# A change to a kernel

A Trainium2 kernel in raw Bass. Each change is traced through the code before it is run; then its result is given, and at the end why.

## The inputs

From the reference program:

~~~python
D_MODEL = 1024
BATCH = 1
SEQ = 1024
DEPTH = 1
MEM_LEN = 256
EPS = 1e-6
CONV_WIDTH = 3
A_WIDTH = D_MODEL // 2
HEAD_DIM = 64
ATTN_WIDTH = D_MODEL // 2
N_Q_HEADS = ATTN_WIDTH // HEAD_DIM
N_KV_HEADS = N_Q_HEADS // 4
KV_WIDTH = N_KV_HEADS * HEAD_DIM
WINDOW = 128
BLOCK = 128
ROPE_THETA = 500000.0
ROT_DIM = HEAD_DIM // 4
MEM_HEADS = 4
MEM_HEAD_DIM = D_MODEL // 8
MEM_WIDTH = MEM_HEADS * MEM_HEAD_DIM
N_BRANCHES = 3
IN_SIZES = (A_WIDTH, A_WIDTH, A_WIDTH, A_WIDTH,
            ATTN_WIDTH, KV_WIDTH, KV_WIDTH, ATTN_WIDTH,
            MEM_WIDTH, MEM_WIDTH,
            N_BRANCHES * D_MODEL)
IN_WIDTH = sum(IN_SIZES)
kernel_name = "hybrid_gated_conv_swa_memxattn_block"
_drawn_inputs = setup_inputs
def setup_inputs(seed: int = 0) -> dict:
    key = jax.random.key(seed)
    ks = jax.random.split(key, 14)
    f32 = jnp.float32
    nrm = lambda k, shape, fan_in: jax.random.normal(k, shape, f32) * (fan_in ** -0.5)
    gain = lambda k, shape: 1.0 + 0.05 * jax.random.normal(k, shape, f32)
    return {
        "x": jax.random.normal(ks[0], (BATCH, SEQ, D_MODEL), f32),
        "mem": jax.random.normal(ks[1], (BATCH, MEM_LEN, D_MODEL), f32),
        "g_pre": gain(ks[2], (DEPTH, D_MODEL)),
        "w_in": nrm(ks[3], (DEPTH, D_MODEL, IN_WIDTH), D_MODEL),
        "w_conv": nrm(ks[4], (DEPTH, CONV_WIDTH, A_WIDTH), CONV_WIDTH),
        "attn_sink": 0.5 * jax.random.normal(ks[5], (DEPTH, N_Q_HEADS), f32),
        "g_mem": gain(ks[6], (DEPTH, D_MODEL)),
        "w_mem_kv": nrm(ks[7], (DEPTH, D_MODEL, 2 * MEM_WIDTH), D_MODEL),
        "w_up_a": nrm(ks[8], (DEPTH, A_WIDTH, D_MODEL), A_WIDTH),
        "w_up_b": nrm(ks[9], (DEPTH, ATTN_WIDTH, D_MODEL), ATTN_WIDTH),
        "w_up_m": nrm(ks[10], (DEPTH, MEM_WIDTH, D_MODEL), MEM_WIDTH),
        "w_out": nrm(ks[11], (DEPTH, D_MODEL, D_MODEL), D_MODEL),
        "g_post": gain(ks[12], (DEPTH, D_MODEL)),
    }
def setup_inputs(seed=0):
    import zlib
    import numpy as np
    out = dict(_drawn_inputs(seed))
    spreads = {}
    factors = {'attn_sink': 64.0, 'g_mem': 8.0, 'w_up_b': 5.012}
    for name, (base, spread) in spreads.items():
        noise = np.random.default_rng([zlib.crc32(name.encode()), seed]).standard_normal(out[name].shape)
        drawn = base * np.exp(spread * noise) if base else spread * noise
        out[name] = __import__('jax').numpy.asarray(drawn.astype(out[name].dtype))
    for name, factor in factors.items():
        out[name] = (out[name] * factor).astype(out[name].dtype)
    return out
~~~

## The kernel

This version passes the check below. Parts that the changes do not touch are left out, as marked.

~~~python
from contextlib import ExitStack, contextmanager
import numpy as np
import concourse.bass as bass
from concourse import mybir
P = 128
D = 1024
SEQ = 1024
KC = D // P
NB = SEQ // P
HALF = 512
AW = D // 2
AC = AW // P
HEAD = 64
GROUP = 4
HEADS = 8
MEM = 256
MHEADS = 4
WIN = 3 * P
EPS = 1e-6
ROPE_THETA = 500000.0
ROT = HEAD // 4
F32 = mybir.dt.float32
F32R = mybir.dt.float32r
ALU = mybir.AluOpType
ACT = mybir.ActivationFunctionType
AX = mybir.AxisListType
T_QKV = 0
T_CONV = T_QKV + 2 + AC
T_MA = T_CONV + 4 * AC
T_ZB = T_MA + 2 * KC
T_MQ = T_ZB + AC
T_MEM = T_MQ + AC
T_MB = T_MEM + 2 * MHEADS
T_ZM = T_MB + 2 * KC
T_MM = T_ZM + AC
T_OUT = T_MM + 2 * KC
# ... lines 37 to 43 left out
def await_count(eng, sem, count):
    if not (isinstance(count, int) and count == 0):
        eng.wait_ge(sem, count)
class Chain:
    def __init__(self, eng, sem):
        self.eng, self.sem, self.base, self.inside, self.turn = eng, sem, 0, 0, None
    def link(self, ins):
        self.inside += 1
        ins.then_inc(self.sem, 1)
        at = self.base + self.inside
        if self.turn is not None:
            i, first, per = self.turn
            at = (i - first) * per + at if first else i * per + at
        self.eng.wait_ge(self.sem, at)
    @contextmanager
    def loop(self, first, end, per):
        self.base, self.inside = self.base + self.inside, 0
        with self.eng.Fori(first, end) as i:
            self.turn = (i, first, per)
            yield i
        assert self.inside == per, (self.inside, per)
        self.base, self.inside, self.turn = self.base + per * (end - first), 0, None
def hybrid_layer(nc, x, mem, w8, wup, wmem, wout, g_pre, g_mem, g_post, w_conv, sink,
                 cos, sin, mask, ident_in, out):
    ctx = ExitStack()
    with ctx:
        def sb(name, shape, dt=F32):
            return ctx.enter_context(nc.sbuf_tensor(name, shape, dt))
        def psum(name, shape):
            return ctx.enter_context(nc.psum_tensor(name, shape, F32))
        def sem(name):
            return ctx.enter_context(nc.semaphore(name))
# ... lines 76 to 79 left out
        def two_names(name, shape):
            with nc.sbuf_tensor(name, shape, F32) as as_f32:
                pass
            return as_f32, sb(name + "_r", shape, F32R)
# ... lines 84 to 130 left out
        tout = area_a[:, TO0:TO0 + 2 * D].rearrange("p (b d) -> p b d", b=2)
        wo_hi = h_hi[:, :, :].rearrange("p k s -> p (k s)")
        wo_lo = h_lo[:, :, :].rearrange("p k s -> p (k s)")
        mb_hi = w_hi[:, :, :].rearrange("p b d -> p (b d)")
        mb_lo = w_lo[:, :, :].rearrange("p b d -> p (b d)")
        pm = psum("pm", [P, 2, SEQ])
        sa = psum("sa", [P, 3, HALF])
        pv = psum("pv", [P, HALF])
        x_landed = [sem(f"x_landed{b}") for b in range(NB)]
        ident_landed = sem("ident_landed")
        small_landed = sem("small_landed")
        st_cleared = sem("st_cleared")
        rope_landed = sem("rope_landed")
        mem_landed = sem("mem_landed")
        gpost_landed = sem("gpost_landed")
        wout_landed = [sem(f"wout_landed{n}") for n in range(2)]
        raw_landed = [sem(f"raw_landed{p}") for p in range(2)]
        xres_landed = [sem(f"xres_landed{p}") for p in range(2)]
        stored = [sem(f"stored{p}") for p in range(2)]
        ssq_act = sem("ssq_act")
        var_made, root_made, xs_made = sem("var_made"), sem("root_made"), sem("xs_made")
        x_turned, h_hi_made, h_made = sem("x_turned"), sem("h_hi_made"), sem("h_made")
        hi_made, lo_made = sem("hi_made"), sem("lo_made")
        tile_done = sem("tile_done")
        up_half_done = sem("up_half_done")
        drained = [sem(f"drained{p}") for p in range(2)]
        swapped, roped = sem("swapped"), sem("roped")
        v_turned, v_made = sem("v_turned"), sem("v_made")
        sig_made, y_made, y_hi_made, y_ready = sem("sig_made"), sem("y_made"), sem("y_hi_made"), sem("y_ready")
        k_split, k_doubled = sem("k_split"), sem("k_doubled")
        q_moved = sem("q_moved")
        q_staged, v_staged = sem("q_staged"), sem("v_staged")
        scored, masked, nm_ready, exped = sem("scored"), sem("masked"), sem("nm_ready"), sem("exped")
        p_ready, turned, pt_act, pt_dve = sem("p_ready"), sem("turned"), sem("pt_act"), sem("pt_dve")
        pv_done, o_taken = sem("pv_done"), sem("o_taken")
        memx_ready, mem_turned, mn_made = sem("memx_ready"), sem("mem_turned"), sem("mn_made")
        mq_staged, mscored, mnm_ready, mexped = sem("mq_staged"), sem("mscored"), sem("mnm_ready"), sem("mexped")
        mp_ready, mturned, merged_done = sem("mp_ready"), sem("mturned"), sem("merged_done")
        wo_hi_made, wo_lo_made = sem("wo_hi_made"), sem("wo_lo_made")
        mb_hi_made, mb_lo_made = sem("mb_hi_made"), sem("mb_lo_made")
        out_half_done = sem("out_half_done")
        sq_made, out_var, out_root, out_ready = sem("sq_made"), sem("out_var"), sem("out_root"), sem("out_ready")
        act_chain, dve_chain = sem("act_chain"), sem("dve_chain")
        block = ctx.enter_context(nc.Block())
        @block.sync
        def _(sp):
            for b in range(NB):
                sp.dma_start(area_m[:, b * D:(b + 1) * D], x[b * P:(b + 1) * P, :]).then_inc(x_landed[b], 16)
                if b == 1:
                    sp.dma_start(ident[:, :], ident_in).then_inc(ident_landed, 16)
                    sp.dma_start(gpre[:, :], g_pre).then_inc(ident_landed, 16)
                if b == 5:
                    sp.dma_start(raw[:, 0, :], w8[0]).then_inc(raw_landed[0], 16)
            sp.dma_start(raw[:, 1, :], w8[1]).then_inc(raw_landed[1], 16)
            for dst, src in ((gmem[:, :], g_mem), (wconv[:, :, :], w_conv), (sinkb[:, :], sink), (maskb[:, :], mask)):
                sp.dma_start(dst, src).then_inc(small_landed, 16)
            sp.wait_ge(x_turned, 8)
            sp.dma_start(cosb, cos).then_inc(rope_landed, 16)
            sp.dma_start(sinb, sin).then_inc(rope_landed, 16)
            with sp.Fori(1, T_MA // 2) as i:
                for p in range(2):
                    sp.wait_ge(lo_made, 2 * i + (p - 1))
                    sp.dma_start(raw[:, p, :], w8[2 * i + p]).then_inc(raw_landed[p], 16)
            def merge_loads(sp, i, t0, w8_0, up0):
                sp.wait_ge(lo_made, 2 * i + (t0 - 1))
                sp.dma_start(raw[:, 0, :], w8[i + w8_0]).then_inc(raw_landed[0], 16)
                sp.wait_ge(lo_made, 2 * i + t0)
                sp.dma_start(raw[:, 1, 0:AW], wup[i + up0]).then_inc(raw_landed[1], 16)
            with sp.Fori(0, KC) as i:
                merge_loads(sp, i, T_MA, T_MA, 0)
            n8 = T_MA + KC
            with sp.Fori(0, AC) as i:
                for p in range(2):
                    sp.wait_ge(lo_made, 2 * i + (T_ZB + p - 1))
                    sp.dma_start(raw[:, p, :], w8[2 * i + (n8 + p)]).then_inc(raw_landed[p], 16)
            n8 += 2 * AC
            sp.wait_ge(pv_done, 2 * NB)
            for b in range(2):
                sp.dma_start(memx[:, b, :], mem[b * P:(b + 1) * P, :]).then_inc(mem_landed, 16)
            with sp.Fori(0, MHEADS) as i:
                for p in range(2):
                    sp.wait_ge(lo_made, 2 * i + (T_MEM + p - 1))
                    sp.dma_start(raw[:, p, :], wmem[2 * i + p]).then_inc(raw_landed[p], 16)
            with sp.Fori(0, KC) as i:
                merge_loads(sp, i, T_MB, n8, KC)
            n8 += KC
            with sp.Fori(0, AC // 2) as i:
                for p in range(2):
                    sp.wait_ge(lo_made, 2 * i + (T_ZM + p - 1))
                    sp.dma_start(raw[:, p, :], w8[2 * i + (n8 + p)]).then_inc(raw_landed[p], 16)
            n8 += AC
            with sp.Fori(0, KC) as i:
                merge_loads(sp, i, T_MM, n8, 2 * KC)
            sp.wait_ge(y_ready, 3 * AC)
            for n in range(2):
                sp.dma_start(wout_raw[:, n * KC * HALF:(n + 1) * KC * HALF], wout[n]).then_inc(wout_landed[n], 16)
            sp.dma_start(gpostb, g_post).then_inc(gpost_landed, 16)
            sp.wait_ge(lo_made, T_OUT)
            for p in range(2):
                sp.dma_start(raw[:, p, :], x[p * P:(p + 1) * P, :]).then_inc(xres_landed[p], 16)
# ... lines 231 to 240 left out
                sp.dma_start(out[SEQ - P:SEQ, cols], tout[:, 1, cols]).then_inc(stored[1], 16)
            sp.wait_ge(stored[0], 16 * (NB // 2))
            sp.wait_ge(stored[1], 16 * (NB // 2 + 1))
        @block.gpsimd
        def _(pool):
            def low_part(p, nth, width=D):
                pool.wait_ge(hi_made, nth)
                nc.gpsimd.tensor_tensor(w_lo[:, p, 0:width], raw[:, p, 0:width], w_hi[:, p, 0:width].bitcast(F32),
                                        ALU.subtract).then_inc(lo_made, 1)
            low_part(0, 1)
            pool.wait_ge(x_turned, 8)
            nc.gpsimd.memset(q_swap, 0.0).then_inc(rope_landed, 16)
            low_part(1, 2)
            for t0, end, width in ((2, T_MA, D), (T_MA, T_ZB, AW), (T_ZB, T_MEM, D),
                                   (T_MB + 2, T_ZM, AW), (T_ZM, T_MM, D), (T_MM, T_OUT, AW)):
                if t0 == T_MB + 2:
                    pool.wait_ge(lo_made, t0)
                with pool.Fori(t0 // 2, end // 2) as i:
                    low_part(0, 2 * i + 1)
                    low_part(1, 2 * i + 2, width)
        @block.tensor
        def _(pe):
            def product(t_half, p, chunks, src_hi, src_lo, nth, first=0, last=None, ready=None):
                last = 2 * chunks if last is None else last
                if first == 0:
                    await_count(pe, drained[p], t_half)
                for step in range(first, last):
                    half, k = divmod(step, chunks)
                    if ready is not None:
                        ready(step)
                    if step == 0:
                        pe.wait_ge(hi_made, nth)
                        pe.wait_ge(lo_made, nth)
                    cols = slice(half * HALF, (half + 1) * HALF)
                    hi, lo = w_hi[:, p, k * P:(k + 1) * P], w_lo[:, p, k * P:(k + 1) * P]
                    pe.matmul(pm[:, p, cols], hi, src_hi[:, k, cols], start=(k == 0), stop=False)
                    pe.matmul(pm[:, p, cols], hi, src_lo[:, k, cols], start=False, stop=False)
                    mm = pe.matmul(pm[:, p, cols], lo, src_hi[:, k, cols], start=False, stop=(k == chunks - 1))
                    if step == 2 * chunks - 1:
                        mm.then_inc(tile_done, 1)
                    elif k == chunks - 1 and chunks == AC:
                        mm.then_inc(up_half_done, 1)
            def from_h(i, t0, q=0, first=0, last=None, ready=None):
                product((t0 + q) // 2 + i, q % 2, KC, h_hi, h_lo, 2 * i + (t0 + q + 1),
                        first, last, ready)
            def from_y(i, t0, first=0, last=None):
                product(t0 // 2 + i, 1, AC, y_hi, y_lo, 2 * i + (t0 + 2), first, last)
            spare = [sa[:, 0, :], sa[:, 1, :], sa[:, 2, :], pv[:, :]]
            def turn_x(n):
                half, k = divmod(n, KC)
                if k == 0:
                    pe.wait_ge(xs_made, 2 * half + 2)
                if n >= 4:
                    pe.wait_ge(h_made, n - 3)
                for b in range(4):
                    src = area_m[:, (4 * half + b) * D + k * P:(4 * half + b) * D + (k + 1) * P]
                    mm = pe.transpose(spare[n % 4][:, b * P:(b + 1) * P], src, ident[:, :])
                mm.then_inc(x_turned, 1)
            def turn_then_wait(step):
                if step % KC == 0:
                    for n in range(step, step + 4):
                        turn_x(n)
                elif step % KC <= 4:
                    turn_x(step + 3)
                pe.wait_ge(h_made, step + 1)
            pe.wait_ge(ident_landed, 32)
            for q in range(2 + AC):
                p = q % 2
                from_h(0, T_QKV, q, ready=turn_then_wait if q == 0 else None)
                if q == 2:
                    pe.wait_ge(drained[1], 1)
                    for n in range(2):
                        for b in range(4):
                            mm = pe.transpose(sa[:, n, b * P:(b + 1) * P],
                                              vT[:, (4 * n + b) * P:(4 * n + b + 1) * P], ident[:, :])
                        mm.then_inc(v_turned, 1)
            def conv_tile(j, q):
                product(2 * j + (T_CONV + q) // 2, q % 2, KC, h_hi, h_lo, 4 * j + (T_CONV + q + 1))
            with pe.Fori(0, AC - 1) as j:
                for q in range(4):
                    conv_tile(j, q)
            def scores(i, g, window):
                if g == 0:
                    pe.wait_ge(q_moved, 32 * i + 32)
                own = slice(g * HEAD, (g + 1) * HEAD)
                low = k_lo[own, window] if isinstance(window, slice) else k_lo_window[own, :]
                for h in range(GROUP):
                    b = h % 3
                    if h < 3:
                        await_count(pe, pt_dve, 2 * i + g)
                        await_count(pe, pt_act, 4 * i + 2 * g)
                        pe.wait_ge(v_made, 2)
                    else:
                        pe.wait_ge(masked, 8 * i + (4 * g + 1))
                    pe.matmul(sa[:, b, 0:WIN], q_stack[:, g, h, :], k_hi[g][:, window], start=True, stop=False)
                    pe.matmul(sa[:, b, 0:WIN], q_stack[own, g, h, :], low,
                              start=False, stop=True).then_inc(scored, 1)
            def turn_probs(i, g):
                pe.wait_ge(p_ready, 2 * i + (g + 1))
                for j, bank in enumerate((2, 0, 1)):
                    for h in range(GROUP):
                        mm = pe.transpose(sa[:, bank, h * P:(h + 1) * P], probs[:, h, j * P:(j + 1) * P], ident[:, :])
                    mm.then_inc(turned, 1)
            def values(i, g):
                if g == 0:
                    pe.wait_ge(v_staged, i + 1)
                    await_count(pe, o_taken, i)
                for j in range(3):
                    if j == 1:
                        pe.wait_ge(pt_dve, 2 * i + (g + 1))
                    else:
                        pe.wait_ge(pt_act, 4 * i + (2 * g + 1 + j // 2))
                    mm = pe.matmul(pv[:, :], vwin[:, j, g, :], probsT[:, j, :, :].rearrange("p h q -> p (h q)"),
                                   start=(g == 0 and j == 0), stop=(g == 1 and j == 2))
                mm.then_inc(pv_done, 1)
            def merge_a(i, window, first=False):
                if not first:
# ... lines 358 to 383 left out
            for q in range(AC):
                from_h(0, T_MQ, q)
                if q == 1:
                    pe.wait_ge(memx_ready, 1)
                    for n in range(4):
                        for kk in range(2):
                            for b in range(2):
                                k = 2 * n + kk
                                mm = pe.transpose(spare[n][:, kk * MEM + b * P:kk * MEM + (b + 1) * P],
                                                  memx[:, b, k * P:(k + 1) * P], ident[:, :])
                        mm.then_inc(mem_turned, 1)
            pe.wait_ge(mn_made, 4)
            parts = ((w_hi, mn_hi), (w_hi, mn_lo), (w_lo, mn_hi))
            for n in range(MHEADS):
# ... lines 398 to 400 left out
                for which, (w, m) in enumerate(parts):
                    if which == 2:
                        pe.wait_ge(lo_made, t + 1)
                    for k in range(KC):
                        mm = pe.matmul(pm[:, p, 0:MEM], w[:, p, k * P:(k + 1) * P], m[:, k, :],
                                       start=(which == 0 and k == 0), stop=(which == 2 and k == KC - 1))
                mm.then_inc(tile_done, 1)
            pe.wait_ge(drained[1], (T_MEM + MHEADS) // 2)
            for n in range(MHEADS):
                p, t = n % 2, T_MEM + MHEADS + n
                pe.wait_ge(hi_made, t + 1)
                for which, (w, m) in enumerate(parts):
                    if which == 2:
                        pe.wait_ge(lo_made, t + 1)
                    for kk in range(2):
                        for b in range(2):
                            mm = pe.matmul(pm[:, 1, b * HALF:(b + 1) * HALF], m[:, 2 * n + kk, b * P:(b + 1) * P],
                                           w[:, p, kk * AW:(kk + 1) * AW],
                                           start=(n == 0 and which == 0 and kk == 0),
                                           stop=(n == MHEADS - 1 and which == 2 and kk == 1))
                            if n < MHEADS - 1 and which == 0 and kk == 0 and b == 0:
                                mm.then_inc(drained[p], 1)
                mm.then_inc(tile_done, 1)
            with pe.Fori(0, KC) as i:
                from_h(i, T_MB, 0, 0, 3)
                pe.wait_ge(mq_staged, i + 1)
                pe.wait_ge(drained[1], (T_MEM + 8) // 2)
                for b in range(2):
                    pe.wait_ge(*((pt_act, i + 4 * NB), (pt_dve, i + 2 * NB))[b])
                    for h in range(2 * b, 2 * b + 2):
                        mm = pe.matmul(sa[:, b, (h % 2) * MEM:(h % 2 + 1) * MEM], mqz[:, h, :], mkT[:, h, :],
                                       start=True, stop=True)
                    mm.then_inc(mscored, 1)
                from_h(i, T_MB, 0, 3)
                pe.wait_ge(mp_ready, i + 1)
                for b in range(2):
                    for h in range(MHEADS):
                        mm = pe.transpose(sa[:, b, h * P:(h + 1) * P], mprobs[:, h, b * P:(b + 1) * P], ident[:, :])
                    mm.then_inc(mturned, 1)
                pe.wait_ge(y_ready, 2 * AC)
                from_y(i, T_MB, 0, 6)
# ... lines 442 to 444 left out
                for h in range(MHEADS):
                    for b in range(2):
                        mm = pe.matmul(pv[:, h * P:(h + 1) * P], mv[:, b, h * P:(h + 1) * P], mprobsT[:, b, h, :],
                                       start=(b == 0), stop=(b == 1))
                mm.then_inc(pv_done, 1)
                from_y(i, T_MB, 6)
            with pe.Fori(0, AC // 2) as i:
# ... lines 452 to 457 left out
            def out_block(i, p, first=False, last=False):
                b_no = 2 * i + p
                pe.wait_ge(drained[p], T_OUT // 2 + i)
                pe.wait_ge(mb_hi_made, b_no + 2)
                pe.wait_ge(mb_lo_made, b_no + 2)
                for half in range(2):
                    for k in range(KC):
                        if first:
                            pe.wait_ge(wo_lo_made, half * KC + k + 1)
                        n = half * KC + k
                        hi = mb_hi[:, (p * KC + k) * P:(p * KC + k + 1) * P]
                        lo = mb_lo[:, (p * KC + k) * P:(p * KC + k + 1) * P]
                        dst = pm[:, p, half * HALF:(half + 1) * HALF]
                        pe.matmul(dst, hi, wo_hi[:, n * HALF:(n + 1) * HALF], start=(k == 0), stop=False)
                        pe.matmul(dst, lo, wo_hi[:, n * HALF:(n + 1) * HALF], start=False, stop=False)
                        mm = pe.matmul(dst, hi, wo_lo[:, n * HALF:(n + 1) * HALF], start=False, stop=(k == KC - 1))
                    if half == 0 and last:
                        mm.then_inc(out_half_done, 1)
                mm.then_inc(tile_done, 1)
            out_block(0, 0, first=True)
            out_block(0, 1)
            with pe.Fori(1, NB // 2 - 1) as i:
                for p in range(2):
                    out_block(i, p)
            out_block(NB // 2 - 1, 0)
            out_block(NB // 2 - 1, 1, last=True)
        @block.scalar
        def _(act):
            def split_next(p, t_half, nth):
                act.wait_ge(raw_landed[p], 16 * t_half + 16)
                nc.scalar.activation(w_hi[:, p, :], raw[:, p, :], ACT.Copy).then_inc(hi_made, 1)
            def after_tile(t0, per, i, p):
                act.wait_ge(tile_done, per * i + (t0 + 1))
                split_next(p, (per // 2) * i + (t0 + 2) // 2, per * i + (t0 + 3))
            act.wait_ge(st_cleared, 1)
            nc.scalar.activation(st[:, 11, 0:1], st[:, 10, 0:1], ACT.Sqrt)
            def high_of_h(n):
                half, k = divmod(n, KC)
                bank = [sa[:, 0, :], sa[:, 1, :], sa[:, 2, :], pv[:, :]][n % 4]
                act.wait_ge(x_turned, n + 1)
                nc.scalar.activation(h_hi[:, k, half * HALF:(half + 1) * HALF], bank, ACT.Identity,
                                     scale=gpre[:, k:k + 1]).then_inc(h_hi_made, 1)
            def square_sum(b):
                act.wait_ge(x_landed[b], 16)
                nc.scalar.activation(area_a[:, b * D:(b + 1) * D], area_m[:, b * D:(b + 1) * D],
                                     ACT.Square, accum_out=st[:, 0, b:b + 1]).then_inc(ssq_act, 1)
            def roots(pair):
                cols = slice(2 * pair, 2 * pair + 2)
                act.wait_ge(var_made, pair + 1)
                nc.scalar.activation(st[:, 2, cols], st[:, 1, cols], ACT.Sqrt).then_inc(root_made, 1)
            for b in range(5):
                square_sum(b)
                if b in (1, 3):
                    roots(b // 2)
            act.wait_ge(ident_landed, 32)
            high_of_h(0)
            square_sum(5)
            for n in (1, 2):
                high_of_h(n)
            roots(2)
            split_next(0, 0, 1)
            for n in range(3, KC):
                high_of_h(n)
            for b in (6, 7):
                square_sum(b)
            roots(3)
            split_next(1, 0, 2)
            for n in range(KC, 2 * KC):
                high_of_h(n)
            act.wait_ge(h_made, 2 * KC)
            for q in range(2 + AC):
                p = q % 2
                act.wait_ge(tile_done, q + 1)
                if q == 1:
                    nc.scalar.copy(vT, pm[:, 1, :]).then_inc(drained[1], 1)
                else:
                    n = q if q == 0 else q - 1
                    if n:
                        act.wait_ge(roped, n)
                    else:
                        act.wait_ge(rope_landed, 48)
                    nc.scalar.copy(q_raw, pm[:, p, :]).then_inc(drained[p], 1)
                    act.wait_ge(drained[p], q // 2 + 1)
                    for row in (0, HEAD):
                        half_rot = ROT // 2
                        act.dma_start(q_swap[row:row + half_rot, :],
                                      q_raw[row + half_rot:row + ROT, :]).then_inc(swapped, 16)
                        act.dma_start(q_swap[row + half_rot:row + ROT, :],
                                      q_raw[row:row + half_rot, :]).then_inc(swapped, 16)
                split_next(p, (q + 2) // 2, q + 3)
                if q == 2:
                    for n in range(2):
                        act.wait_ge(v_turned, n + 1)
                        nc.scalar.copy(vtok[:, 4 * n:4 * n + 4, :],
                                       sa[:, n, :].rearrange("p (b d) -> p b d", b=4)).then_inc(v_made, 1)
                    act.wait_ge(k_split, 1)
                    for g in range(2):
                        own, other = slice(g * HEAD, (g + 1) * HEAD), slice((1 - g) * HEAD, (2 - g) * HEAD)
                        act.dma_start(k_hi_f32[g][other, :], k_hi_f32[g][own, :]).then_inc(k_doubled, 16)
            def conv_tiles(j):
                act.wait_ge(tile_done, 4 * j + (T_CONV + 1))
                act.wait_ge(drained[1], 2 * j + T_CONV // 2)
                nc.scalar.copy(conv_c, pm[:, 0, :]).then_inc(drained[0], 1)
                split_next(0, 2 * j + (T_CONV + 2) // 2, 4 * j + (T_CONV + 3))
                after_tile(T_CONV + 1, 4, j, 1)
                after_tile(T_CONV + 2, 4, j, 0)
            def conv_z(j):
                act.wait_ge(tile_done, 4 * j + (T_CONV + 4))
                act.wait_ge(drained[1], 2 * j + (T_CONV // 2 + 1))
                nc.scalar.activation(sig, pm[:, 1, :], ACT.Sigmoid).then_inc(sig_made, 1)
                split_next(1, 2 * j + (T_CONV + 5) // 2, 4 * j + (T_CONV + 6))
                act.wait_ge(y_made, j + 1)
                nc.scalar.activation(y_hi[:, j, :], sig, ACT.Copy).then_inc(y_hi_made, 1)
            with act.Fori(0, AC - 1) as j:
                conv_tiles(j)
                conv_z(j)
            def exps(i, g):
                act.wait_ge(nm_ready, 2 * i + (g + 1))
                nc.scalar.activation(st[:, 4, 4:8], st[:, 4, 0:4], ACT.Exp)
                for h in range(GROUP):
                    ins = nc.scalar.activation(probs[:, h, :], probs[:, h, :], ACT.Exp,
                                               bias=st[:, 3, h:h + 1], accum_out=st[:, 5, h:h + 1])
                ins.then_inc(exped, 1)
            def take_probs(i, g):
                await_count(act, pv_done, 2 * i + g)
                for n, (j, bank) in enumerate(((0, 2), (2, 1))):
                    act.wait_ge(turned, 6 * i + (3 * g + j + 1))
                    nc.scalar.copy(probsT[:, j, :, :],
                                   sa[:, bank, :].rearrange("p (h q) -> p h q", h=GROUP)).then_inc(pt_act, 1)
            def move_q(i):
                act.wait_ge(q_staged, i + 1)
                for g in range(2):
                    own, other = slice(g * HEAD, (g + 1) * HEAD), slice((1 - g) * HEAD, (2 - g) * HEAD)
                    act.dma_start(q_stack_f32[other, g, :, :], q_low[own, :, :]).then_inc(q_moved, 16)
            def merge_a(i, more=True):
                take_probs(i, 0)
                exps(i, 1)
                act.wait_ge(tile_done, 2 * i + (T_MA + 1))
                act.wait_ge(drained[1], i + T_MA // 2)
                nc.scalar.activation(sig, pm[:, 0, :], ACT.Sigmoid).then_inc(drained[0], 1)
                split_next(0, i + (T_MA + 2) // 2, 2 * i + (T_MA + 3))
                if more:
                    move_q(i + 1)
                take_probs(i, 1)
                act.wait_ge(tile_done, 2 * i + (T_MA + 2))
                split_next(1, i + (T_MA + 2) // 2, 2 * i + (T_MA + 4))
            move_q(0)
            conv_tiles(AC - 1)
# ... lines 606 to 614 left out
            def gated(i, q, t0, n0):
                p = q
                act.wait_ge(tile_done, 2 * i + (t0 + q + 1))
                act.wait_ge(y_ready, 2 * i + (n0 + q))
                nc.scalar.activation(sig, pm[:, p, :], ACT.Sigmoid).then_inc(sig_made, 1)
                split_next(p, i + (t0 + q + 2) // 2, 2 * i + (t0 + q + 3))
                act.wait_ge(y_made, 2 * i + (n0 + q + 1))
                nc.scalar.activation(y_hi[:, 2 * i + q, :], sig, ACT.Copy).then_inc(y_hi_made, 1)
# ... lines 623 to 630 left out
            for n in range(2 * MHEADS):
                p, t = n % 2, T_MEM + n
                act.wait_ge(tile_done, t + 1)
                if n < MHEADS:
                    nc.scalar.copy(mkT[:, n, :], pm[:, p, 0:MEM]).then_inc(drained[p], 1)
                elif n == 2 * MHEADS - 1:
                    nc.scalar.copy(mv, pm[:, 1, :].rearrange("p (b d) -> p b d", b=2)).then_inc(drained[1], 1)
                split_next(p, (t + 2) // 2, t + 3)
            act.wait_ge(y_ready, 2 * AC)
            with act.Fori(0, KC) as i:
# ... lines 641 to 647 left out
                nc.scalar.activation(sig, pm[:, 0, :], ACT.Sigmoid).then_inc(drained[0], 1)
                split_next(0, i + (T_MB + 2) // 2, 2 * i + (T_MB + 3))
                act.wait_ge(mturned, 2 * i + 1)
                act.wait_ge(pv_done, i + 2 * NB)
                nc.scalar.copy(mprobsT[:, 0, :, :],
                               sa[:, 0, :].rearrange("p (h q) -> p h q", h=MHEADS)).then_inc(pt_act, 1)
                act.wait_ge(tile_done, 2 * i + (T_MB + 2))
                split_next(1, i + (T_MB + 2) // 2, 2 * i + (T_MB + 4))
            act.wait_ge(merged_done, KC)
            with act.Fori(0, AC // 2) as i:
                for q in range(2):
                    gated(i, q, T_ZM, 2 * AC)
            def gate_m(i, more):
                act.wait_ge(tile_done, 2 * i + (T_MM + 1))
                act.wait_ge(merged_done, i + KC)
                nc.scalar.activation(sig, pm[:, 0, :], ACT.Sigmoid).then_inc(drained[0], 1)
                if more:
                    split_next(0, i + (T_MM + 2) // 2, 2 * i + (T_MM + 3))
                    act.wait_ge(tile_done, 2 * i + (T_MM + 2))
                    split_next(1, i + (T_MM + 2) // 2, 2 * i + (T_MM + 4))
            act.wait_ge(y_ready, 3 * AC)
            with act.Fori(0, KC - 1) as i:
                gate_m(i, True)
            gate_m(KC - 1, False)
            def wout_high(steps):
                for n in steps:
                    act.wait_ge(wout_landed[n // KC], 16)
                    nc.scalar.activation(wo_hi[:, n * HALF:(n + 1) * HALF], wout_raw[:, n * HALF:(n + 1) * HALF],
                                         ACT.Copy).then_inc(wo_hi_made, 1)
            def merged_high(p, at, k0=0, k1=KC):
                dst = mb_hi[:, (p * KC + k0) * P:(p * KC + k1) * P].rearrange("p (k q) -> p k q", k=k1 - k0)
                nc.scalar.activation(dst, merged[:, k0:k1, at], ACT.Copy).then_inc(mb_hi_made, 1)
# ... lines 680 to 686 left out
            def out_block(i, p, more, last=False):
                if last:
# ... lines 689 to 692 left out
                    nc.scalar.activation(squares[:, p, HALF:D], pm[:, p, HALF:D], ACT.Square,
                                         accum_out=st[:, 6, 3:4]).then_inc(sq_made, 1)
                else:
                    act.wait_ge(tile_done, 2 * i + (T_OUT + p + 1))
                    nc.scalar.activation(squares[:, p, :], pm[:, p, :], ACT.Square,
                                         accum_out=st[:, 6, p:p + 1]).then_inc(sq_made, 1)
                if more:
                    merged_high(p, bass.ds((2 * i + (p + 2)) * P, P))
                act.wait_ge(out_var, 2 * i + (p + 1))
                nc.scalar.activation(st[:, 8, p:p + 1], st[:, 7, p:p + 1], ACT.Sqrt).then_inc(out_root, 1)
            for p in range(2):
                out_block(0, p, True)
            with act.Fori(1, NB // 2 - 1) as i:
                for p in range(2):
                    out_block(i, p, True)
            out_block(NB // 2 - 1, 0, False)
            out_block(NB // 2 - 1, 1, False, last=True)
        @block.vector
        def _(dve):
            chain = Chain(dve, dve_chain)
            link = chain.link
            def inv_root(var, root, r, t):
                link(nc.vector.reciprocal(r, root))
                link(nc.vector.tensor_tensor(t, r, r, ALU.mult))
                link(nc.vector.tensor_tensor(t, t, var, ALU.mult))
                link(nc.vector.tensor_scalar(t, t, -0.5, 1.5, ALU.mult, ALU.add))
                link(nc.vector.tensor_tensor(r, r, t, ALU.mult))
            nc.vector.memset(st[:, :, :], 0.0).then_inc(st_cleared, 1)
            dve.wait_ge(st_cleared, 1)
            def scale_pair(pair):
                cols = slice(2 * pair, 2 * pair + 2)
                dve.wait_ge(ssq_act, 2 * pair + 2)
                nc.vector.tensor_scalar(st[:, 1, cols], st[:, 0, cols], 1.0 / D, EPS, ALU.mult,
                                        ALU.add).then_inc(var_made, 1)
                dve.wait_ge(var_made, pair + 1)
                dve.wait_ge(root_made, pair + 1)
                inv_root(st[:, 1, cols], st[:, 2, cols], st[:, 9, cols], st[:, 10, cols])
                for b in range(2 * pair, 2 * pair + 2):
                    ins = nc.vector.tensor_scalar(area_m[:, b * D:(b + 1) * D], area_m[:, b * D:(b + 1) * D],
                                                  st[:, 9, b:b + 1], None, ALU.mult)
                ins.then_inc(xs_made, 1)
            scale_pair(0)
            scale_pair(1)
            dve.wait_ge(ident_landed, 32)
            for n in range(2 * KC):
                half, k = divmod(n, KC)
                cols = slice(half * HALF, (half + 1) * HALF)
                bank = [sa[:, 0, :], sa[:, 1, :], sa[:, 2, :], pv[:, :]][n % 4]
                if n == 3:
                    scale_pair(2)
                if n == KC:
                    scale_pair(3)
                dve.wait_ge(h_hi_made, n + 1)
                nc.vector.scalar_tensor_tensor(out=h_lo[:, k, cols], in0=bank, scalar=gpre[:, k:k + 1],
                                               in1=h_hi[:, k, cols].bitcast(F32), op0=ALU.mult,
                                               op1=ALU.subtract).then_inc(h_made, 1)
            dve.wait_ge(rope_landed, 48)
            for n in range(1 + AC):
                dst = kT if n == 0 else qT[:, n - 1, :]
                dve.wait_ge(drained[0 if n == 0 else (n + 1) % 2], 1 if n == 0 else (n + 1) // 2 + 1)
                link(nc.vector.tensor_tensor(dst, q_raw, cosb, ALU.mult))
                dve.wait_ge(swapped, 64 * (n + 1))
                link(nc.vector.tensor_tensor(rot_t, q_swap, sinb, ALU.mult))
                nc.vector.tensor_tensor(dst, dst, rot_t, ALU.add).then_inc(roped, 1)
                if n == 0:
                    dve.wait_ge(roped, 1)
                    for g in range(2):
                        own = slice(g * HEAD, (g + 1) * HEAD)
                        link(nc.vector.tensor_copy(k_hi[g][own, :], kT[own, :]))
                        ins = nc.vector.tensor_tensor(k_lo[own, :], kT[own, :], k_hi_f32[g][own, :], ALU.subtract)
                    ins.then_inc(k_split, 1)
            dve.wait_ge(roped, 1 + AC)
            dve.wait_ge(small_landed, 64)
            nc.vector.memset(conv_cu[:, 0:1], 0.0)
            link(nc.vector.memset(conv_cu[:, SEQ + 1:SEQ + 2], 0.0))
            def tap_weight(j, tap):
                return wconv[:, tap, j:j + 1] if isinstance(j, int) else wconv[:, tap, bass.ds(j, 1)]
            def conv_tiles(j):
                dve.wait_ge(tile_done, 4 * j + (T_CONV + 2))
                dve.wait_ge(drained[0], 2 * j + (T_CONV // 2 + 1))
                nc.vector.tensor_tensor(conv_cu[:, 1:SEQ + 1], pm[:, 1, :], conv_c, ALU.mult).then_inc(drained[1], 1)
                dve.wait_ge(drained[1], 2 * j + (T_CONV // 2 + 1))
                link(nc.vector.tensor_scalar(conv_t, conv_cu[:, 0:SEQ], tap_weight(j, 0), None, ALU.mult))
                for tap in (1, 2):
                    link(nc.vector.scalar_tensor_tensor(out=conv_t, in0=conv_cu[:, tap:tap + SEQ],
                                                        scalar=tap_weight(j, tap), in1=conv_t,
                                                        op0=ALU.mult, op1=ALU.add))
                dve.wait_ge(tile_done, 4 * j + (T_CONV + 3))
                nc.vector.tensor_tensor(conv_t, pm[:, 0, :], conv_t, ALU.mult).then_inc(drained[0], 1)
            def conv_z(j):
                dve.wait_ge(sig_made, j + 1)
                dve.wait_ge(drained[0], 2 * j + (T_CONV // 2 + 2))
                nc.vector.tensor_tensor(sig, pm[:, 1, :], sig, ALU.mult).then_inc(drained[1], 1)
                dve.wait_ge(drained[1], 2 * j + (T_CONV // 2 + 2))
                nc.vector.tensor_tensor(sig, conv_t, sig, ALU.mult).then_inc(y_made, 1)
                dve.wait_ge(y_hi_made, j + 1)
                nc.vector.tensor_tensor(y_lo[:, j, :], sig, y_hi[:, j, :].bitcast(F32),
                                        ALU.subtract).then_inc(y_ready, 1)
                dve.wait_ge(y_ready, j + 1)
            with chain.loop(0, AC - 1, 3) as j:
# ... lines 793 to 796 left out
            def stage_q(i, at, window=None):
                await_count(dve, q_moved, 32 * i)
                own = [slice(g * HEAD, (g + 1) * HEAD) for g in range(2)]
                if window is not None:
                    nc.vector.tensor_copy(k_lo_window, k_lo[:, window].bitcast(F32))
                for g in range(2):
                    ins = nc.vector.tensor_copy(q_stack[own[g], g, :, :], qT[own[g], :, at])
                link(ins)
                for g in range(2):
                    ins = nc.vector.tensor_tensor(q_low[own[g], :, :], qT[own[g], :, at],
                                                  q_stack_f32[own[g], g, :, :], ALU.subtract)
                ins.then_inc(q_staged, 1)
# ... lines 809 to 821 left out
            def softmax_tail(i, g):
                dve.wait_ge(exped, 2 * i + (g + 1))
                link(nc.vector.tensor_tensor(st[:, 5, 4:8], st[:, 5, 0:4], st[:, 4, 4:8], ALU.add))
                link(nc.vector.reciprocal(st[:, 6, 0:4], st[:, 5, 4:8]))
                for h in range(GROUP):
                    ins = nc.vector.tensor_scalar(probs[:, h, :], probs[:, h, :], st[:, 6, h:h + 1], None, ALU.mult)
                ins.then_inc(p_ready, 1)
            def take_probs(i, g):
                dve.wait_ge(turned, 6 * i + (3 * g + 2))
                await_count(dve, pv_done, 2 * i + g)
                nc.vector.tensor_copy(probsT[:, 1, :, :],
                                      sa[:, 0, :].rearrange("p (h q) -> p h q", h=GROUP)).then_inc(pt_dve, 1)
            def take_output(i, at):
                dve.wait_ge(pv_done, 2 * i + 2)
                nc.vector.tensor_copy(qT[:, :, at], pv[:, :].rearrange("p (c q) -> p c q", c=AC)).then_inc(o_taken, 1)
            def merge_a(i, window, mask_at, before, after, after_window=None):
                if before is not None:
                    take_output(i - 1, before)
                link(nc.vector.tensor_copy(vwin[:, :, 0, 0:HEAD], vtok[:, window, 0:HEAD]))
                nc.vector.tensor_copy(vwin[:, :, 1, HEAD:P], vtok[:, window, HEAD:P]).then_inc(v_staged, 1)
                softmax_tail(i, 0)
                take_probs(i, 0)
                softmax_head(i, 1, mask_at)
                softmax_tail(i, 1)
                if after is not None:
                    stage_q(i + 1, after, after_window)
                take_probs(i, 1)
            def gate_up_a(i):
                dve.wait_ge(tile_done, 2 * i + (T_MA + 2))
                dve.wait_ge(drained[0], i + (T_MA // 2 + 1))
                at = i if isinstance(i, int) else bass.ds(i, 1)
                nc.vector.tensor_tensor(merged[:, at, :], sig, pm[:, 1, :], ALU.mult).then_inc(drained[1], 1)
            LINKS_A = 10
# ... lines 855 to 874 left out
            def gated(i, q, t0, n0):
                p = q
                dve.wait_ge(sig_made, 2 * i + (n0 + q + 1))
                nc.vector.tensor_tensor(sig, pm[:, p, :], sig, ALU.mult).then_inc(drained[p], 1)
                dve.wait_ge(drained[p], i + ((t0 + q) // 2 + 1))
                at = bass.ds(2 * i + q, 1)
                nc.vector.tensor_tensor(sig, qT[:, at, :], sig, ALU.mult).then_inc(y_made, 1)
                dve.wait_ge(y_hi_made, 2 * i + (n0 + q + 1))
                nc.vector.tensor_tensor(y_lo[:, at, :], sig, y_hi[:, at, :].bitcast(F32),
                                        ALU.subtract).then_inc(y_ready, 1)
                dve.wait_ge(y_ready, 2 * i + (n0 + q + 1))
# ... lines 886 to 900 left out
            def take_mq(q):
                dve.wait_ge(tile_done, T_MQ + q + 1)
                nc.vector.tensor_copy(qT[:, q, :], pm[:, q % 2, :]).then_inc(drained[q % 2], 1)
# ... lines 904 to 915 left out
            def memory_low(n):
                width = AW if n == T_MB + 1 - T_MEM else D
                dve.wait_ge(lo_made, T_MEM + n)
                dve.wait_ge(hi_made, T_MEM + n + 1)
                nc.vector.tensor_tensor(w_lo[:, n % 2, 0:width], raw[:, n % 2, 0:width],
                                        w_hi[:, n % 2, 0:width].bitcast(F32), ALU.subtract).then_inc(lo_made, 1)
# ... lines 922 to 929 left out
            def stage_mq(at):
                nc.vector.tensor_copy(mqz, qT[:, :, at]).then_inc(mq_staged, 1)
            def merge_in(i, t0, n0):
                dve.wait_ge(tile_done, 2 * i + (t0 + 2))
                dve.wait_ge(drained[0], i + (t0 // 2 + 1))
                nc.vector.tensor_tensor(sig, sig, pm[:, 1, :], ALU.mult).then_inc(drained[1], 1)
                dve.wait_ge(drained[1], i + (t0 // 2 + 1))
                at = i if isinstance(i, int) else bass.ds(i, 1)
                nc.vector.tensor_tensor(merged[:, at, :], merged[:, at, :], sig, ALU.add).then_inc(merged_done, 1)
            def merge_b(i, here, after):
# ... lines 940 to 959 left out
            LINKS_B = 3
# ... lines 961 to 972 left out
            def wout_low(steps):
                for n in steps:
                    dve.wait_ge(wo_hi_made, n + 1)
                    nc.vector.tensor_tensor(wo_lo[:, n * HALF:(n + 1) * HALF], wout_raw[:, n * HALF:(n + 1) * HALF],
                                            wo_hi[:, n * HALF:(n + 1) * HALF].bitcast(F32),
                                            ALU.subtract).then_inc(wo_lo_made, 1)
            def merged_low(p, at, nth, k0=0, k1=KC):
                cols = slice((p * KC + k0) * P, (p * KC + k1) * P)
                dve.wait_ge(mb_hi_made, nth)
                nc.vector.tensor_tensor(mb_lo[:, cols].rearrange("p (k q) -> p k q", k=k1 - k0), merged[:, k0:k1, at],
                                        mb_hi[:, cols].bitcast(F32).rearrange("p (k q) -> p k q", k=k1 - k0),
                                        ALU.subtract).then_inc(mb_lo_made, 1)
            def last_merge(half):
                cols = slice(half * HALF, (half + 1) * HALF)
                if half == 0:
                    dve.wait_ge(up_half_done, 3 * KC)
                    link(nc.vector.tensor_tensor(sig[:, cols], sig[:, cols], pm[:, 1, cols], ALU.mult))
                else:
                    dve.wait_ge(tile_done, T_OUT)
                    nc.vector.tensor_tensor(sig[:, cols], sig[:, cols], pm[:, 1, cols], ALU.mult).then_inc(drained[1], 1)
                    dve.wait_ge(drained[1], T_OUT // 2)
                nc.vector.tensor_tensor(merged[:, KC - 1, cols], merged[:, KC - 1, cols], sig[:, cols],
                                        ALU.add).then_inc(merged_done, 1)
# ... lines 996 to 1005 left out
            def out_block(i, p, more, last=False):
                halves = [slice(0, HALF), slice(HALF, D)] if last else [slice(0, D)]
                def times_g(cols):
                    return nc.vector.tensor_tensor(tout[:, p, cols], pm[:, p, cols], gpostb[:, cols], ALU.mult)
# ... lines 1010 to 1012 left out
                if last:
# ... lines 1014 to 1016 left out
                    link(nc.vector.tensor_tensor(total, st[:, 6, 2:3], st[:, 6, 3:4], ALU.add))
                else:
                    dve.wait_ge(sq_made, 2 * i + (p + 1))
                nc.vector.tensor_scalar(var, total, 1.0 / D, EPS, ALU.mult, ALU.add).then_inc(out_var, 1)
# ... lines 1021 to 1038 left out
def _units(np_, w, order):
    rows = w.shape[0]
    u = w.reshape(rows // P, P, w.shape[1] // P, P)[:, :, order, :]
    return np_.ascontiguousarray(u.transpose(2, 1, 0, 3)).reshape(len(order), P, rows)
# ... lines 1043 to 1056 left out
def kernel(x, mem, g_pre, w_in, w_conv, attn_sink, g_mem, w_mem_kv, w_up_a, w_up_b, w_up_m, w_out, g_post):
    import concourse.bacc as bacc
    from concourse.bass_utils import run_bass_kernel_spmd as run
    w_in = np.asarray(w_in)[0]
    pair = np.concatenate([np.r_[c * HEAD:(c + 1) * HEAD, (c + GROUP) * HEAD:(c + GROUP + 1) * HEAD]
                           for c in range(AC)])
    start = np.cumsum([0, AW, AW, AW, AW, AW, P, P, AW, AW, AW])
    a_b, a_c, a_x, a_z, b_q, b_k, b_v, b_z, m_q, m_z, gates = start
    cols = [np.arange(b_k, b_k + P), np.arange(b_v, b_v + P), b_q + pair]
    for c in range(AC):
        cols += [np.arange(s + c * P, s + (c + 1) * P) for s in (a_c, a_x, a_b, a_z)]
    cols += [np.arange(gates, gates + D), b_z + pair, np.arange(m_q, m_q + AW),
             np.arange(gates + D, gates + 2 * D), np.arange(m_z, m_z + AW),
             np.arange(gates + 2 * D, gates + 3 * D)]
    w8 = _units(np, w_in[:, np.concatenate(cols)], np.arange(w_in.shape[1] // P))
    wup = np.concatenate([_units(np, w, np.arange(KC)) for w in
                          (np.asarray(w_up_a)[0], np.asarray(w_up_b)[0][pair], np.asarray(w_up_m)[0])])
    w_kv = np.asarray(w_mem_kv)[0]
    wmem = np.concatenate([_units(np, w_kv, np.arange(MHEADS)),
# ... lines 1076 to 1079 left out
    def columns(g):
        return np.ascontiguousarray(np.asarray(g)[0].reshape(-1, P).T)
# ... lines 1082 to 1090 left out
    ins = [nc.dram_tensor(f"in_{n}", a.shape, F32, kind="ExternalInput").ap() for n, a in arrays.items()]
    out = nc.dram_tensor("out_0", (SEQ, D), F32, kind="ExternalOutput").ap()
# ... lines 1093 to 1096 left out
~~~

## The check

Each version is built for the chip and then run in the instruction-level simulator with its race detector on. The run must end, and the outputs must be finite and agree with the reference within bounds. A version can fail by a data race, a semaphore race, a deadlock, NaN or inf, wrong values, a read of memory that it has not written, or a refusal by the build. The simulator fills memory that was never written with NaN and refuses most reads of bytes that still belong to an earlier tile.

## Change 1, to the kernel above

~~~diff
--- before.py
+++ after.py
@@ -176,10 +176,9 @@
         def _(sp):
             for b in range(NB):
                 sp.dma_start(area_m[:, b * D:(b + 1) * D], x[b * P:(b + 1) * P, :]).then_inc(x_landed[b], 16)
-                if b == 1:
+                if b == 3:
                     sp.dma_start(ident[:, :], ident_in).then_inc(ident_landed, 16)
                     sp.dma_start(gpre[:, :], g_pre).then_inc(ident_landed, 16)
-                if b == 5:
                     sp.dma_start(raw[:, 0, :], w8[0]).then_inc(raw_landed[0], 16)
             sp.dma_start(raw[:, 1, :], w8[1]).then_inc(raw_landed[1], 16)
             for dst, src in ((gmem[:, :], g_mem), (wconv[:, :, :], w_conv), (sinkb[:, :], sink), (maskb[:, :], mask)):
@@ -286,18 +285,24 @@
             def from_y(i, t0, first=0, last=None):
                 product(t0 // 2 + i, 1, AC, y_hi, y_lo, 2 * i + (t0 + 2), first, last)
             spare = [sa[:, 0, :], sa[:, 1, :], sa[:, 2, :], pv[:, :]]
-            def turn_x(n):
+            def turn_x(n, pairs=(0, 1)):
                 half, k = divmod(n, KC)
-                if k == 0:
+                if k == 0 and n > 0:
                     pe.wait_ge(xs_made, 2 * half + 2)
                 if n >= 4:
                     pe.wait_ge(h_made, n - 3)
-                for b in range(4):
+                for b in [2 * pair + b for pair in pairs for b in range(2)]:
                     src = area_m[:, (4 * half + b) * D + k * P:(4 * half + b) * D + (k + 1) * P]
                     mm = pe.transpose(spare[n % 4][:, b * P:(b + 1) * P], src, ident[:, :])
-                mm.then_inc(x_turned, 1)
+                if pairs[-1] == 1:
+                    mm.then_inc(x_turned, 1)
             def turn_then_wait(step):
-                if step % KC == 0:
+                if step == 0:
+                    for pair in range(2):
+                        pe.wait_ge(xs_made, pair + 1)
+                        for n in range(4):
+                            turn_x(n, (pair,))
+                elif step == KC:
                     for n in range(step, step + 4):
                         turn_x(n)
                 elif step % KC <= 4:
@@ -505,22 +510,19 @@
                 cols = slice(2 * pair, 2 * pair + 2)
                 act.wait_ge(var_made, pair + 1)
                 nc.scalar.activation(st[:, 2, cols], st[:, 1, cols], ACT.Sqrt).then_inc(root_made, 1)
-            for b in range(5):
+            for b in range(4):
                 square_sum(b)
                 if b in (1, 3):
                     roots(b // 2)
+            split_next(0, 0, 1)
+            square_sum(4)
             act.wait_ge(ident_landed, 32)
-            high_of_h(0)
-            square_sum(5)
-            for n in (1, 2):
+            for n in range(KC):
                 high_of_h(n)
-            roots(2)
-            split_next(0, 0, 1)
-            for n in range(3, KC):
-                high_of_h(n)
-            for b in (6, 7):
-                square_sum(b)
-            roots(3)
+                if n in (2, 4, 5):
+                    square_sum({2: 5, 4: 6, 5: 7}[n])
+                    if n != 4:
+                        roots(2 if n == 2 else 3)
             split_next(1, 0, 2)
             for n in range(KC, 2 * KC):
                 high_of_h(n)
@@ -738,10 +740,8 @@
                 half, k = divmod(n, KC)
                 cols = slice(half * HALF, (half + 1) * HALF)
                 bank = [sa[:, 0, :], sa[:, 1, :], sa[:, 2, :], pv[:, :]][n % 4]
-                if n == 3:
-                    scale_pair(2)
-                if n == KC:
-                    scale_pair(3)
+                if n in (4, 7):
+                    scale_pair(n // 3 + 1)
                 dve.wait_ge(h_hi_made, n + 1)
                 nc.vector.scalar_tensor_tensor(out=h_lo[:, k, cols], in0=bank, scalar=gpre[:, k:k + 1],
                                                in1=h_hi[:, k, cols].bitcast(F32), op0=ALU.mult,
~~~

### Trace

1. The hunks in order.
   - Sync: `ident`, `gpre` and `w8[0]` loads now all go out after x block 3. Touches `ident_landed`, `raw_landed[0]`, buffer `raw[:, 0, :]`.
   - Tensor, `turn_x`: gains `pairs`, skips the `xs_made` wait for n = 0, and increments `x_turned` only when the call ends with pair 1. Touches banks `sa[0..2]`, `pv`.
   - Tensor, `turn_then_wait`: step 0 transposes pair 0 for n = 0..3, then pair 1; step KC keeps the old form.
   - Scalar: four squares instead of five before `split_next(0, 0, 1)`, then `square_sum(4)`, the `ident_landed` wait, and a loop of `high_of_h(n)` with squares 5, 6, 7 and `roots(2)`, `roots(3)` put after n = 2, 4, 5. Touches `ssq_act`, `root_made`, `var_made`, `hi_made`, `h_hi_made`, `area_a`, `st`.
   - Vector: `scale_pair(2)` and `scale_pair(3)` move from n = 3 and n = 8 to n = 4 and n = 7 (4 // 3 + 1 = 2, 7 // 3 + 1 = 3).

2. Sync hunk. Does any consumer see a count that is no longer reached? `ident_landed` still receives 2 × 16 = 32, matching `wait_ge(ident_landed, 32)` on three engines. `raw_landed[0]` gets 16 from `w8[0]`, and `split_next(0, 0, 1)` waits for 16 × 0 + 16 = 16. The old `w8[0]` load had no wait in front of it, so issuing it two x blocks sooner removes no ordering. Closed by those two waits.

3. Tensor step 0. `pe.wait_ge(xs_made, pair + 1)`: at pair 0 it needs 1, the last write of `scale_pair(0)`, covering blocks 0 and 1. `turn_x(0..3, (0,))` reads `area_m` blocks 0, 1 and writes columns 0:256 of the four spare banks. At pair 1 it needs 2, reads blocks 2, 3, writes columns 256:512, and `pairs[-1] == 1` increments `x_turned` to 1, 2, 3, 4. Could the Scalar engine read a bank that is still half filled? `high_of_h(0)` waits `x_turned >= 1`, set by the last transpose of bank 0, and earlier pair-0 transposes precede it; the Trainium skill's TensorE page has matmuls completing in program order. Interleaving banks also does no harm to accumulation, since each transpose overwrites its own columns. Closed.

4. Later turns. Step 1 calls `turn_x(4)` with `h_made >= 1`; step 4 calls `turn_x(7)` with `h_made >= 4`; step 8 calls n = 8..11, with `xs_made >= 4` at n = 8 and `h_made >= 5..8`; steps 9..12 call n = 12..15. Every n from 0 to 15 occurs once, so `x_turned` ends at 16 as before. The `pairs=(0, 1)` default gives b = 0, 1, 2, 3 in the old order.

5. Scalar prefix. Squares 0, 1, `roots(0)` waits `var_made >= 1`; squares 2, 3, `roots(1)` waits 2. The Vector engine reaches `scale_pair(0)` with `ssq_act >= 2` and `scale_pair(1)` with `ssq_act >= 4`, both before its loop. No cycle. `split_next(0, 0, 1)` makes `hi_made` 1, which `low_part(0, 1)` turns into `lo_made` 1 without needing anything later. `square_sum(4)` brings `ssq_act` to 5.

6. Scalar loop against Vector loop, first trips. Scalar: `high_of_h(0)`, `high_of_h(1)`, `high_of_h(2)` wait for `x_turned` 1, 2, 3, all supplied by step 3. They bring `h_hi_made` to 3. Vector: n = 0, 1, 2 wait `h_hi_made` 1, 2, 3 and bring `h_made` to 3. These trips run through.

7. After n = 2 on Scalar: `square_sum({2: 5, ...}[n])` brings `ssq_act` to 6. Since n != 4, `roots(2)` follows at once, with `act.wait_ge(var_made, pair + 1)`, that is `var_made >= 3`. Who supplies the third increment? `var_made` is incremented in `scale_pair(pair)`, and two calls have run, so the value is 2. The third is `scale_pair(2)`.

   On Vector, where does `scale_pair(2)` stand? `if n in (4, 7): scale_pair(n // 3 + 1)` puts it at the head of trip n = 4. Trip n = 3 comes first, with `dve.wait_ge(h_hi_made, n + 1)`, that is `h_hi_made >= 4`. The value is 3. The fourth increment is from `high_of_h(3)`, which stands after `roots(2)` in the Scalar loop.

   So Scalar holds at `var_made` 2 < 3, and Vector holds at `h_hi_made` 3 < 4. Each is the only supplier of the other at this place.

8. Can either engine get past its wait? The Scalar and Vector queues are strict FIFO by the Trainium skill's PSUM page, and a `wait_ge` in an engine's stream holds what follows it. No other printed line increments `var_made` or `h_hi_made`; any use in left-out parts of the Scalar or Vector programs would come later in the same streams. The left-out lines 76 to 130 lie before the engine programs start. In the version before the change `scale_pair(2)` stood at the head of trip n = 3, ahead of the `h_hi_made >= 4` wait, and Scalar had done only `high_of_h(0..2)` before `roots(2)`: that pairing closed, and moving it to n = 4 opens it.

9. What the other engines do then. Tensor finishes steps 0 to 2, with `turn_x(4)` and `turn_x(5)`; at step 3 it does `turn_x(6)` (`h_made >= 3` holds) and stops at `pe.wait_ge(h_made, 4)`, since `h_made` is 3. Sync stops at `x_turned >= 8`, with `x_turned` at 7; GpSimd stops at the same count after `low_part(0, 1)`. Nothing there feeds `var_made` or `h_hi_made`.

10. The second move. `roots(3)` after n = 5 on Scalar waits `var_made >= 4`, from `scale_pair(3)` at Vector n = 7; Vector n = 6 first needs `h_hi_made >= 7`, from `high_of_h(6)`, which follows `roots(3)`. The same shape of cycle, hidden behind the first.

11. Remaining hazard: `x_turned >= 8` frees space for `cosb`, `sinb`, `q_swap`. In the new order `turn_x(7)` needs `h_made >= 4`, hence `high_of_h(3)`, which follows square 5. Squares 0 to 5 would still precede that count, as they did before. No race from this place is shown, and it is not reached in any case.

12. Weighing. The cycle between `roots(2)` and Vector trip n = 3 depends on no timing and is met on every schedule, before any output is stored. No earlier race, unwritten read or illegal operand appeared in the printed lines. The forecast is a hang.

Verdict before the run: it deadlocks (chance of passing: 2 in 100).

### Result

The version deadlocked.

~~~text
DeadlockException: Deadlock detected!
simulate(): machine quiescent with 54 timeline(s) still parked — deadlock:
  core 0 I-3021: parked on SemWait { wait: SyncWait { sync_type: semaphore, id: 123, ant_name: Some("var_made"), wait_mode: sem_ge_imm, wait_value: Some(3), wait_reg: None }, receive_overhead_ns: 8 }
  core 0 I-333: parked on SemWait { wait: SyncWait { sync_type: semaphore, id: 126, ant_name: Some("x_turned"), wait_mode: sem_ge_imm, wait_value: Some(8), wait_reg: None }, receive_overhead_ns: 8 }
  core 0 I-3698: parked on SemWait { wait: SyncWait { sync_type: semaphore, id: 127, ant_name: Some("h_hi_made"), wait_mode: sem_ge_imm, wait_value: Some(4), wait_reg: None }, receive_overhead_ns: 7 }
[cut]
~~~

## Trying a fix

Steps 7 and 9 found it: the parked waits are Scalar's `var_made` 3 in `roots(2)`, Vector's `h_hi_made` 4 at n = 3 and an `x_turned` 8 wait. Step 10's twin needs the same cure, so both `scale_pair` calls move one trip earlier.

~~~diff
--- before.py
+++ after.py
@@ -741,5 +741,5 @@
                 cols = slice(half * HALF, (half + 1) * HALF)
                 bank = [sa[:, 0, :], sa[:, 1, :], sa[:, 2, :], pv[:, :]][n % 4]
-                if n in (4, 7):
+                if n in (3, 6):
                     scale_pair(n // 3 + 1)
                 dve.wait_ge(h_hi_made, n + 1)
~~~

3 // 3 + 1 = 2 and 6 // 3 + 1 = 3, so the pairs stay right. At n = 3 `ssq_act` 6 needs only square 5, after `high_of_h(2)`; at n = 6 `ssq_act` 8 needs square 7, after `high_of_h(5)`. Both roots are then fed before Vector asks for a later `h_hi_made`. The risk left is an overlap in the unprinted buffer layout that the earlier split or later squares expose, which looks small. Chance of passing: 91 in 100.

The patched version passed the check.

The run confirms that both cycles are gone and that no second fault stood behind them in the simulator; the patched version was not run on a chip. The patch cures the fault. It gives up one move of the change, since `scale_pair(2)` is back at n = 3, and takes `scale_pair(3)` one trip before the change's place, still ahead of its old n = 8. The run did not test the two moves apart.

## Why change 1 failed

An engine's stream stops at its wait, so two engines hang when each waits for an increment that stands behind the other's wait. The change made such a pair by moving a supplier: with `scale_pair(2)` at n = 4, the third `var_made` increment came after Vector's wait for `h_hi_made` 4, whose supplier `high_of_h(3)` follows Scalar's wait for `var_made` 3. Before the change, `scale_pair(2)` headed trip n = 3, ahead of that trip's wait, and `scale_pair(3)` at n = 8 met a `roots(3)` placed after `high_of_h(7)`. A chip would hang too, because the cycle depends on no timing.

The trace in hindsight. Step 7 decided the case, and step 9 accounts for the third parked wait. One count in step 1 is off, without effect on the verdict: the old Scalar stream ran six squares (0 to 5) before `split_next(0, 0, 1)`, not five; five is the length of its first loop. Step 10's second cycle was not reached in the failing run; the patched version does not have it, since `scale_pair(3)` now heads trip n = 6. Step 11 rested on left-out lines for where `cosb`, `sinb` and `q_swap` lie. The passing run settles for the simulator that the half-filled banks of step 3 and the reuse in step 11 raise no objection; it settles nothing about the chip.

To carry over. When work is moved within two engines' loops that feed each other, take each wait that the move touches, whether the wait itself moved or its supplier did, and check that the supplier does not stand behind a wait whose own supplier follows the first wait. Do so for every moved call and not the first alone.
